# A change to a kernel

A Trainium2 kernel in raw Bass. Each change is traced through the code before it is run; then its result is given, and at the end why.

## The inputs

From the reference program:

~~~python
D_MODEL = 2048
BATCH = 1
SEQ = 256
DEPTH = 1
BRANCH_WIDTH = 1024
N_BRANCHES = 3
BLOCK_Q = 128
NORM_EPS = 1e-6
DA_HEADS = 8
DA_HEAD_DIM = 64
DA_V_DIM = 2 * DA_HEAD_DIM
ML_HEADS = 4
ML_QK_DIM = 128
ML_V_DIM = 256
ML_CONV = 4
ML_CHUNK = 64
ML_QK_WIDTH = 2 * ML_HEADS * ML_QK_DIM
DSA_HEADS = 8
DSA_LATENT = 256
DSA_V_DIM = 128
IDX_HEADS = 16
IDX_DIM = 64
IDX_TOPK_MAX = 256
IN_SPLITS = (
    DA_HEADS * 2 * DA_HEAD_DIM,
    DA_HEADS * 2 * DA_HEAD_DIM,
    DA_HEADS * DA_V_DIM,
    BRANCH_WIDTH,
    ML_QK_WIDTH,
    ML_HEADS * ML_V_DIM,
    2 * ML_HEADS,
    BRANCH_WIDTH,
    BRANCH_WIDTH,
    DSA_HEADS * DSA_LATENT,
    DSA_LATENT,
    IDX_HEADS * IDX_DIM,
    IDX_DIM,
    IDX_HEADS,
    BRANCH_WIDTH,
    N_BRANCHES * D_MODEL,
)
N_IN = sum(IN_SPLITS)
kernel_name = "hybrid_diffattn_mlstm_dsa_gated"
_drawn_inputs = setup_inputs
def setup_inputs(seed: int = 0) -> dict:
    key = jax.random.key(seed)
    ks = jax.random.split(key, 16)
    nrm = jax.random.normal
    f32 = jnp.float32
    x = nrm(ks[0], (BATCH, SEQ, D_MODEL), f32)
    pre_norm_g = 1.0 + 0.02 * nrm(ks[1], (DEPTH, D_MODEL), f32)
    w_in = nrm(ks[2], (DEPTH, D_MODEL, N_IN), f32) * (D_MODEL ** -0.5)
    da_lambda = 0.1 * nrm(ks[3], (DEPTH, 4, DA_HEAD_DIM), f32)
    da_norm_g = 1.0 + 0.02 * nrm(ks[4], (DEPTH, DA_V_DIM), f32)
    ml_conv_w = nrm(ks[5], (DEPTH, ML_CONV, ML_QK_WIDTH), f32) * (ML_CONV ** -0.5)
    ml_conv_b = 0.02 * nrm(ks[6], (DEPTH, ML_QK_WIDTH), f32)
    base = jnp.stack([jnp.zeros((ML_HEADS,), f32), jnp.linspace(3.0, 6.0, ML_HEADS, dtype=f32)])
    ml_gate_b = base[None] + 0.1 * nrm(ks[7], (DEPTH, 2, ML_HEADS), f32)
    ml_norm_g = 1.0 + 0.02 * nrm(ks[8], (DEPTH, ML_V_DIM), f32)
    dsa_kv_norm_g = 1.0 + 0.02 * nrm(ks[9], (DEPTH, DSA_LATENT), f32)
    dsa_ik_norm_g = 1.0 + 0.02 * nrm(ks[10], (DEPTH, IDX_DIM), f32)
    dsa_w_uv = nrm(ks[11], (DEPTH, DSA_HEADS, DSA_LATENT, DSA_V_DIM), f32) * (DSA_LATENT ** -0.5)
    w_branch = nrm(ks[12], (DEPTH, N_BRANCHES, BRANCH_WIDTH, D_MODEL), f32) * (BRANCH_WIDTH ** -0.5)
    w_out = nrm(ks[13], (DEPTH, D_MODEL, D_MODEL), f32) * (D_MODEL ** -0.5)
    post_norm_g = 1.0 + 0.02 * nrm(ks[14], (DEPTH, D_MODEL), f32)
    return {"x": x, "pre_norm_g": pre_norm_g, "w_in": w_in, "da_lambda": da_lambda,
            "da_norm_g": da_norm_g, "ml_conv_w": ml_conv_w, "ml_conv_b": ml_conv_b,
            "ml_gate_b": ml_gate_b, "ml_norm_g": ml_norm_g, "dsa_kv_norm_g": dsa_kv_norm_g,
            "dsa_ik_norm_g": dsa_ik_norm_g, "dsa_w_uv": dsa_w_uv, "w_branch": w_branch,
            "w_out": w_out, "post_norm_g": post_norm_g}
def setup_inputs(seed=0):
    import zlib
    import numpy as np
    out = dict(_drawn_inputs(seed))
    spreads = {}
    factors = {'da_lambda': 8.0,
     'da_norm_g': 4.81,
     'ml_conv_b': 8.0,
     'ml_norm_g': 7.666,
     'dsa_kv_norm_g': 8.0,
     'dsa_ik_norm_g': 3.815,
     'post_norm_g': 3.942}
    for name, (base, spread) in spreads.items():
        noise = np.random.default_rng([zlib.crc32(name.encode()), seed]).standard_normal(out[name].shape)
        drawn = base * np.exp(spread * noise) if base else spread * noise
        out[name] = __import__('jax').numpy.asarray(drawn.astype(out[name].dtype))
    for name, factor in factors.items():
        out[name] = (out[name] * factor).astype(out[name].dtype)
    return out
~~~

## The kernel

This version passes the check below. Parts that the changes do not touch are left out, as marked.

~~~python
import math
from contextlib import ExitStack
import concourse.bass as bass
from concourse import mybir
F32 = mybir.dt.float32
F32R = mybir.dt.float32r
ALU = mybir.AluOpType
ACT = mybir.ActivationFunctionType
AX = mybir.AxisListType
P = 128
D_MODEL = 2048
SEQ = 256
TILES = SEQ // P
KT = D_MODEL // P
WIDTH = 1024
YT = WIDTH // P
# ... lines 17 to 19 left out
DA_HEADS, DA_DIM, DA_V = 8, 64, 128
ML_HEADS, ML_QK, ML_V, ML_CONV = 4, 128, 256, 4
# ... lines 22 to 40 left out
FULL_UNITS = KT // UNIT_KT
HALF_UNITS = YT // UNIT_KT
# ... lines 43 to 48 stand in the diff
    def __init__(self, unit0, group0, turns, units, groups):
        self.unit0, self.group0, self.turns, self.units, self.groups = unit0, group0, turns, units, groups
# ... lines 51 to 61 left out
PB = PA.next(4, 2 * FULL_UNITS, 2)
PC = PB.next(4, 2 * FULL_UNITS, 2)
PAIR_UNITS = FULL_UNITS + HALF_UNITS
PP = [PC.next(4, PAIR_UNITS, 2)]
# ... lines 66 to 78 left out
class Steps:
    def __init__(self, engine, sem):
        self.engine, self.sem, self.base, self.k, self.per, self.i = engine, sem, 0, 0, 0, 0
    def enter(self, i, per):
        self.base, self.i, self.per, self.k = self.base + self.k, i, per, 0
# ... lines 84 to 86 left out
    def step(self, instruction):
        self.k += 1
        instruction.then_inc(self.sem, 1)
        self.engine.wait_ge(self.sem, self.i * self.per + (self.base + self.k))
def build(nc, x, pre_norm_g, w_in, da_lambda, da_norm_g, ml_conv_w, ml_conv_b, ml_gate_b, ml_norm_g,
          dsa_kv_norm_g, dsa_ik_norm_g, dsa_w_uv, w_branch, w_out, post_norm_g, out):
    with ExitStack() as ctx:
        def sb(name, shape, dt=F32):
            return ctx.enter_context(nc.sbuf_tensor(name, shape, dt))
        def sem(name):
            return ctx.enter_context(nc.semaphore(name))
# ... lines 98 to 102 left out
        area0 = sb("area0", [P, TILES, 4096])
        area1 = sb("area1", [P, TILES, 4096])
        yhi = sb("yhi", [P, YT, SEQ], F32R)
        ylo = sb("ylo", [P, YT, SEQ], F32R)
# ... lines 107 to 111 left out
        ident = sb("ident", [P, P])
# ... lines 113 to 118 left out
        ml_g = sb("ml_g", [P, ML_V])
# ... lines 120 to 130 left out
        den, rden = tiny[:, 32:34], tiny[:, 34:36]
        dsa_negmax_c, dsa_sum_c, dsa_rsum_c = tiny[:, 36:38], tiny[:, 38:40], tiny[:, 40:42]
        da_ss = tiny[:, 44:60].rearrange("p (h t) -> p h t", t=TILES)
# ... lines 134 to 140 left out
        gate_wide = bass.AP(tiny, 116, [[168, P], [ML_HEADS, 2], [2 * ML_HEADS, TILES], [1, 32]])
# ... lines 142 to 147 left out
        def view(base, at, *shape):
            n = 1
            for s in shape:
                n *= s
            flat = base[:, at:at + n]
            if len(shape) == 2:
                return flat.rearrange("p (a b) -> p a b", a=shape[0])
            if len(shape) == 3:
                return flat.rearrange("p (a b c) -> p a b c", a=shape[0], b=shape[1])
            return flat
        ya_blk = sb("ya_blk", [P, TILES, 256])
        early = mixed[:, :, :].rearrange("p t n -> p (t n)")
        x_sb = mixed
        da_qk = area0[:, :, 0:2 * WIDTH].rearrange("p t (n w) -> p n t w", n=2)
        da_qkT = view(early, 768, 2, SEQ)
        da_s = view(early, 1280, 2, 3 * P)
        da_a = view(early, 2048, 3 * P)
        da_aT = view(early, 2432, 3 * P)
        da_sig = view(early, 2816, TILES, P)
        da_sq = view(early, 3072, TILES, P)
        ml_qk = area1[:, :, 0:WIDTH].rearrange("p t (a w) -> p a t w", a=2)
        ml_xT = view(early, 3578, 2, ML_CONV - 1 + SEQ)
        ml_cT = view(early, 1030, 2, SEQ)
        ml_sT = view(early, 1542, 2, SEQ)
# ... lines 172 to 177 stand in the diff
        ml_v = view(scratch, 768, TILES, ML_V + 1)
        ml_to = view(scratch, 1282, TILES, ML_V)
        ml_tz = view(scratch, 1794, TILES, ML_V)
        ml_negM = view(scratch, 2306, ML_HEADS, SEQ)
        row_a, row_b, row_c, row_negM = (scratch[0:ML_HEADS, 1282 + SEQ * n:1282 + SEQ * (n + 1)] for n in range(4))
        row_one = scratch[0:ML_HEADS, 768:768 + SEQ]
        gate_rows = view(early, 3584, 2, SEQ)
        rows_T = view(ya_blk[:, 1, :], 0, 2, TILES, 32)
        rows_d = nc.dram_tensor("gate_rows", (ML_HEADS, SEQ), F32, kind="Internal").ap()
        kv_sq = view(area1[:, 1, :], 0, TILES, DSA_LATENT)
        ik_sq = view(area1[:, 1, :], 512, TILES, IDX_DIM)
        ik2 = view(area1[:, 0, :], 512, TILES, 2 * IDX_DIM)
        rows_g = ya_blk[0:KT, 0, 0:P]
        dsa_v = view(area1[:, 0, :], 0, TILES, WIDTH)
        sig = view(area1[:, 1, :], 0, TILES, GROUP)
        prod = view(area1[:, 1, :], 1024, TILES, GROUP)
        room0, room1 = area1[:, 0, 2048:3072], area1[:, 1, 2048:3072]
        iqT = [area0[:, g, 2048:2048 + 4 * SEQ].rearrange("p (j s) -> p j s", j=4) for g in range(2)]
        idx_acc = view(scratch, 2048, 3 * P)
        select = view(scratch, 768, 3 * P)
        idx_relu = view(room1, 0, 2, 3 * P)
        dsa_qT = view(scratch, 2432, 2, SEQ)
        dsa_pT = view(room1, 512, 3 * P)
        dsa_s = view(scratch, 1152, 3 * P)
        dsa_sig = view(scratch, 1536, TILES, P)
        yb_T = [view(room0, 0, 4, SEQ), view(scratch, 768, 4, SEQ)]
        yc_T = view(area0[:, 0, :], 2048, 4, SEQ)
        MERGED_AT = {7: (0,), 8: (1,), 9: (2, 3), 10: (4,), 11: (5,)}
        merged_T = [view(area0[:, c // 2, :], 1024 * (c % 2), 4, SEQ) for c in range(3)]
        out_sb = area0[:, :, 0:D_MODEL]
        x_again = area0[:, :, D_MODEL:2 * D_MODEL]
        post_g = area1[:, 0, D_MODEL:2 * D_MODEL]
        stream = [[ctx.enter_context(nc.psum_tensor(f"stream{g}{t}", [P, GROUP], F32)) for t in range(TILES)]
                  for g in range(2)]
        M = [ctx.enter_context(nc.psum_tensor(f"mixer{n}", [P, GROUP], F32)) for n in range(4)]
# ... lines 213 to 217 left out
        iq_group0 = PC.group0 + 2 * IQ_TURN
# ... lines 219 to 230 left out
        units_done = sem("units_done")
        banks_free = sem("banks_free")
# ... lines 233 to 248 left out
        da_ms, da_std, ya_ready = sem("da_ms"), sem("da_std"), sem("ya_ready")
        rows_stored, rows_spread = sem("rows_stored"), sem("rows_spread")
        rows_squared, cols_spread = sem("rows_squared"), sem("cols_spread")
        ml_fetched, ml_xT_ready = sem("ml_fetched"), sem("ml_xT_ready")
        ml_conv, ml_ts, ml_cT_ready = sem("ml_conv"), sem("ml_ts"), sem("ml_cT_ready")
        ml_arg, ml_exp, ml_E_ready, ml_scores = sem("ml_arg"), sem("ml_exp"), sem("ml_E_ready"), sem("ml_scores")
        ml_w_ready, ml_num, ml_h_ready = sem("ml_w_ready"), sem("ml_num"), sem("ml_h_ready")
# ... lines 256 to 262 stand in the diff
        iq_block, iq_taken = sem("iq_block"), sem("iq_taken")
        idx_scores, idx_relu_ready, idx_added = sem("idx_scores"), sem("idx_relu_ready"), sem("idx_added")
# ... lines 265 to 282 left out
        def _(sp):
            def load_group(units, part, i, k0, source, col, ahead=False, waited=False):
                for u in range(units):
# ... lines 286 to 289 left out
                    sp.dma_start(raw[:, slot, :, :],
                                 source[:, UNIT_KT * u:UNIT_KT * (u + 1), bass.ds(col, GROUP)]
# ... lines 292 to 348 left out
            with sp.Fori(0, 2) as i:
                for g in range(2):
                    load_group(FULL_UNITS, PC, i, g * FULL_UNITS, w_in_d, i * 2 * GROUP + (COL_DSA_Q + g * GROUP))
            for turn, col in ((2, COL_IQ), (3, COL_DSA_Z)):
                for g in range(2):
                    load_group(FULL_UNITS, PC, 0, (2 * turn + g) * FULL_UNITS, w_in_d, col + g * GROUP)
# ... lines 355 to 370 left out
            for i in range(PP[2].turns):
# ... lines 372 to 375 left out
                if i < TILES:
                    sp.wait_ge(ylo_ready, 13)
# ... lines 378 to 387 left out
        def _(pool):
            steps = Steps(pool, pool_step)
            steps.step(nc.gpsimd.memset(ident[:, :], 0.0))
            nc.gpsimd.affine_select(out=ident[:, :], in_=ident[:, :], compare_op=ALU.not_equal, fill=1.0, base=0,
# ... lines 392 to 404 left out
            pool.wait_ge(banks_free, 4 + 2 * PC.group0)
            pool.wait_ge(rows_spread, 16 * ML_HEADS)
            pool.wait_ge(cols_spread, 2)
            conv_cols = cols[:, 0:40].rearrange("p (j a h) -> p a h j", a=2, h=ML_HEADS)
            with pool.Fori(0, PC.turns) as i:
                pool.wait_ge(units_done, PC.unit(i, 0))
                nc.gpsimd.tensor_copy(ml_v[:, :, 0:ML_V], area1[:, :, bass.ds(i * ML_V + WIDTH, ML_V)]
                                      ).then_inc(ml_fetched, 1)
                nc.gpsimd.tensor_copy(conv_h[:, :, :],
                                      conv_cols[:, :, bass.ds(i, 1), :].rearrange("p a h j -> p a (h j)")
                                      ).then_inc(ml_fetched, 1)
                nc.gpsimd.tensor_copy(acol_h, acol[:, :, bass.ds(i, 1)].rearrange("p t h -> p (t h)")
# ... lines 417 to 425 stand in the diff
                                        ALU.mult).then_inc(ml_E_ready, 1)
                pool.wait_ge(ml_h_ready, i * 2 + 4)
# ... lines 428 to 434 stand in the diff
                fetch_iw(p * 2 + (IW0 + 2))
        @block.scalar
        def _(act):
            def round_unit(part, i, k):
# ... lines 439 to 444 left out
                nc.scalar.activation(whi[:, slot, :, 0:width], raw[:, slot, :, 0:width], ACT.Copy
                                     ).then_inc(whi_ready, 1)
            def take_group(part, i, k_end, bank_pair, to, width=GROUP):
                act.wait_ge(units_done, part.unit(i, k_end))
                for t in range(TILES):
                    nc.scalar.activation(to[t], stream[bank_pair][t][:, 0:width], ACT.Copy, scale=rstdx[:, t:t + 1]
# ... lines 451 to 453 left out
            nc.scalar.activation(cols[:, 40:56], M[0][:, 0:KT], ACT.Copy).then_inc(cols_ready, 1)
            act.wait_ge(cols_ready, 1)
            def x_high(k):
                nc.scalar.activation(xhi[:, k, :], x_bank(k)[:, (k % 2) * SEQ:(k % 2 + 1) * SEQ], ACT.Copy,
                                     scale=cols[:, 40 + k:41 + k]).then_inc(xhi_ready, 1)
            def round_half(u, j):
                act.wait_ge(raw_landed[u] if j else half_landed[u], 16)
                nc.scalar.activation(whi[:, u, j, :], raw[:, u, j, :], ACT.Copy
# ... lines 462 to 466 left out
            for b in range(1, 8):
# ... lines 468 to 475 left out
                elif b < 4:
                    round_unit(PA0, 0, b - AHEAD)
            def square_x(t):
                nc.scalar.activation(area1[:, t, 0:D_MODEL], x_sb[:, t, :], ACT.Square,
                                     accum_out=ssx[:, t:t + 1]).then_inc(ssx_ready, 1)
            def take_da(part, i, g, of_turn):
                take_group(part, i, (g + 1) * FULL_UNITS, (part.group0 + g) % 2,
                           [area0[:, t, bass.ds(i * 2 * GROUP + (of_turn * 2 + g) * GROUP, GROUP)]
# ... lines 484 to 519 left out
            nc.scalar.activation(cols[:, 0:40], M[3][:, 0:40], ACT.Copy).then_inc(cols_ready, 1)
            act.wait_ge(row_ready, 2)
            nc.scalar.activation(row_c, row_c, ACT.Exp, scale=-1.0).then_inc(row_act, 1)
            nc.scalar.dma_start(rows_d, row_negM).then_inc(rows_stored, 16)
            def square_o(h):
# ... lines 525 to 527 left out
                for t in range(TILES):
                    nc.scalar.activation(da_sq[:, t, :], area0[:, t, h * P:(h + 1) * P], ACT.Square,
                                         accum_out=da_ss[:, h, t:t + 1]).then_inc(da_squared, 1)
            for i in range(PB.turns):
                for s in range(2):
                    h = i * 2 + s
                    for u in range(FULL_UNITS):
# ... lines 535 to 537 left out
                        if u == 1:
                            nc.scalar.activation(da_sig, area0[:, :, bass.ds(h * P + 3 * WIDTH, P)], ACT.Tanh,
                                                 scale=0.5).then_inc(da_tz, 1)
# ... lines 541 to 548 left out
                        if u == 6:
                            act.wait_ge(da_aT_psum, h + 1)
                            nc.scalar.activation(da_aT, M[3][:, 0:3 * P], ACT.Copy).then_inc(da_aT_ready, 1)
                    take_group(PB, i, (s + 1) * FULL_UNITS, (PB.group0 + s) % 2,
                               [area1[:, t, bass.ds(i * 2 * GROUP + s * GROUP, GROUP)] for t in range(TILES)])
# ... lines 554 to 562 stand in the diff
                        act.wait_ge(ml_arg, i * 2 + 2)
                        nc.scalar.activation(ml_E, ml_E, ACT.Exp).then_inc(ml_exp, 1)
                    if v == 11:
                        act.wait_ge(ml_gated, i + 1)
                        nc.scalar.activation(ml_to, area1[:, :, bass.ds(i * ML_V + 2 * WIDTH, ML_V)], ACT.Tanh,
# ... lines 568 to 573 stand in the diff
                        for t in range(TILES):
# ... lines 575 to 593 stand in the diff
                act.wait_ge(units_done, part.unit(i, FULL_UNITS))
                act.wait_ge(prod_ready, i * 2 + (2 * n0 + 2))
                for t in range(TILES):
                    nc.scalar.activation(sig[:, t, :], stream[part.group0 % 2][t][:, :], ACT.Tanh,
                                         scale=half_rstdx[:, t:t + 1]).then_inc(gate_tanh, 1)
# ... lines 599 to 612 left out
            nc.scalar.activation(chi[:, :, :], cT, ACT.Copy).then_inc(chi_ready, 1)
# ... lines 614 to 618 left out
            def round_y(b, turned):
                nc.scalar.activation(yhi[:, 2 * b:2 * b + 2, :], turned, ACT.Copy).then_inc(yhi_ready, 1)
# ... lines 621 to 623 left out
            for g in range(2):
                round_unit(PV, 0, g)
                act.wait_ge(units_done, PV.unit0 + g + 1)
                for t in range(TILES):
                    nc.scalar.activation(dsa_v[:, t, g * GROUP:(g + 1) * GROUP], stream[(PV.group0 + g) % 2][t][:, :],
                                         ACT.Copy).then_inc(v_taken, 1)
            with act.Fori(0, PP[1].turns) as i:
                for v in range(PAIR_UNITS):
# ... lines 632 to 634 left out
                    if u == 2:
# ... lines 636 to 641 left out
                        nc.scalar.activation(dsa_sig, area0[:, :, bass.ds(h * P + 3 * WIDTH, P)], ACT.Tanh,
                                             scale=0.5).then_inc(dsa_tz, 1)
                    if u == 3:
                        act.wait_ge(dsa_pT_psum, h + 1)
                        nc.scalar.activation(dsa_pT, M[2][:, 0:3 * P], ACT.Copy).then_inc(dsa_pT_ready, 1)
                    if v == FULL_UNITS - 1:
                        gates(PP[1], i, 4)
            def merged_high(b):
# ... lines 650 to 655 left out
                nc.scalar.activation(xhi[:, 2 * b:2 * b + 2, :], turned, ACT.Copy).then_inc(merged_hi, 1)
# ... lines 657 to 699 left out
        def _(dve):
            steps = Steps(dve, dve_step)
            def turn_block(to, of, n):
                p, c = n // 4, n % 4
                return nc.vector.transpose(to[c * 32:(c + 1) * 32, :, :, p * 32:(p + 1) * 32],
                                           of[p * 32:(p + 1) * 32, :, :, c * 32:(c + 1) * 32])
            def split_unit(part, i, k):
# ... lines 707 to 710 left out
                nc.vector.tensor_tensor(wlo[:, slot, :, 0:width], raw[:, slot, :, 0:width],
                                        whi[:, slot, :, 0:width].bitcast(F32), ALU.subtract).then_inc(wlo_ready, 1)
# ... lines 713 to 715 left out
            nc.vector.memset(spare[2], 0.0).then_inc(ml_h_ready, 2)
            nc.vector.memset(spare[3], 0.0).then_inc(ml_gated, 1)
            nc.vector.memset(spare[4], 0.0).then_inc(ylo_ready, 1)
# ... lines 719 to 723 left out
            def x_low(k):
                dve.wait_ge(xhi_ready, k + 1)
                nc.vector.scalar_tensor_tensor(xlo[:, k, :], x_bank(k)[:, (k % 2) * SEQ:(k % 2 + 1) * SEQ],
                                               cols[:, 40 + k:41 + k], xhi[:, k, :].bitcast(F32),
                                               ALU.mult, ALU.subtract).then_inc(xlo_ready, 1)
            def split_half(u, j):
                dve.wait_ge(whi_ready if j else half_whi, u + 1)
                nc.vector.tensor_tensor(wlo[:, u, j, :], raw[:, u, j, :], whi[:, u, j, :].bitcast(F32),
                                        ALU.subtract).then_inc(wlo_ready if j else half_wlo, 1)
# ... lines 733 to 751 left out
            nc.vector.reciprocal(rstdx, rstdx).then_inc(rstdx_ready, 1)
# ... lines 753 to 758 left out
            for v in range(2 * FULL_UNITS):
# ... lines 760 to 783 left out
                if v == 3:
# ... lines 785 to 793 left out
                    nc.vector.scalar_tensor_tensor(gate_in[:, :, ML_HEADS:], gate_in[:, :, ML_HEADS:], 0.0, forget_t,
                                                   ALU.min, ALU.subtract).then_inc(kv_normed, 1)
# ... lines 796 to 806 left out
            def turn_qk(h, blocks):
                if h == 0:
                    dve.wait_ge(banks_free, 4 + 2 * PA.group0)
                for n in blocks:
                    last = turn_block(da_qkT.rearrange("p n (t s) -> p n t s", t=TILES),
# ... lines 812 to 814 left out
            def turn_prep(n):
# ... lines 816 to 819 left out
                turn_block(cT.rearrange("p c (t s) -> p c t s", t=TILES),
# ... lines 821 to 840 left out
            steps.step(nc.vector.tensor_tensor(row_a, gate_rows[0:ML_HEADS, 0, :], row_c, ALU.subtract))
# ... lines 842 to 844 left out
            def turn_ml(i, blocks):
# ... lines 846 to 849 left out
                for n in blocks:
                    last = turn_block(ml_xT[:, :, ML_CONV - 1:].rearrange("p a (t s) -> p a t s", t=TILES),
# ... lines 852 to 855 left out
            for i in range(PB.turns):
                steps.enter(0, 2 * 7)
                for s in range(2):
                    h = i * 2 + s
                    for u in range(FULL_UNITS):
                        split_unit(PB, i, s * FULL_UNITS + u)
                        if u == 0 and h == DA_HEADS - 1:
# ... lines 863 to 869 left out
                        if u in (3, 5, 6) and h == DA_HEADS - 1:
                            turn_ml(0, {3: range(6), 5: range(6, 11), 6: range(11, 16)}[u])
                        if u == 3 and h == DA_HEADS - 1:
                            dve.wait_ge(rows_squared, 1)
                            for n, to in enumerate((acol, guard)):
                                nc.vector.tensor_copy(to, rows_T[:, n, :, 0:ML_HEADS]).then_inc(cols_spread, 1)
                        if u in (3, 5, 6) and h < DA_HEADS - 1:
                            turn_qk(h + 1, {3: range(6), 5: range(6, 11), 6: range(11, 16)}[u])
                        if u == 1:
                            dve.wait_ge(da_tz, h + 1)
                            z = area0[:, :, bass.ds(h * P + 3 * WIDTH, P)]
# ... lines 881 to 892 left out
                        if u == 4:
                            dve.wait_ge(da_exp, h * 4 + 4)
                            steps.step(nc.vector.reciprocal(da_rsum_c, da_sum_c))
# ... lines 896 to 903 left out
                        if u == 7:
                            dve.wait_ge(da_av, h + 1)
                            nc.vector.tensor_copy(area0[:, :, h * P:(h + 1) * P],
# ... lines 907 to 909 left out
            dve.wait_ge(da_squared, TILES * DA_HEADS)
            nc.vector.tensor_scalar(da_ss, da_ss, 1.0 / DA_V, EPS, ALU.mult, ALU.add).then_inc(da_ms, 1)
# ... lines 912 to 923 stand in the diff
            def take_iq(g):
                for j in range(4):
                    if j < 3:
                        dve.wait_ge(iq_block, 3 * g + j + 1)
                    else:
                        dve.wait_ge(units_done, PC.unit(IQ_TURN, (g + 1) * FULL_UNITS))
                    nc.vector.tensor_reduce(iqT[g][:, j, TOPK:], iq_banks[j][:, 0:2 * LATE].rearrange("p (a s) -> p s a", a=2),
                                            AX.X, ALU.add).then_inc(iq_taken, 1)
                nc.vector.memset(spare[0], 0.0).then_inc(banks_free, TILES)
# ... lines 933 to 938 stand in the diff
                        dve.wait_ge(ml_xT_ready, i + 1)
                        dve.wait_ge(ml_fetched, i * 4 + 4)
# ... lines 941 to 952 left out
                    if v == 3:
                        nc.vector.tensor_scalar(ml_E[:, 0:SEQ], ml_negM[:, bass.ds(i, 1), :].rearrange("p h s -> p (h s)"),
# ... lines 955 to 966 stand in the diff
                                                       ).then_inc(ml_cT_ready, 1)
                        if take:
# ... lines 969 to 975 left out
                    if v == 11:
                        dve.wait_ge(ml_num, i + 1)
                        for t in range(TILES):
                            total = M[2 + t][:, ML_V:ML_V + 1]
                            steps.step(nc.vector.tensor_scalar(den[:, t:t + 1], total, -1.0, guard_h[:, t:t + 1],
# ... lines 981 to 991 stand in the diff
                        steps.step(nc.vector.scalar_tensor_tensor(ml_to, ml_to, 1.0, z, ALU.add, ALU.mult))
                        steps.step(nc.vector.scalar_tensor_tensor(ml_tz, ml_tz, 1.0, ml_to, ALU.add, ALU.mult))
                        nc.vector.tensor_tensor(z, ml_tz, ml_g[:, :].unsqueeze(1).broadcast_to([P, TILES, ML_V]),
                                                ALU.mult).then_inc(ml_gated, 1)
# ... lines 996 to 1002 stand in the diff
            nc.vector.tensor_scalar(ml_ss, ml_ss, 1.0 / ML_V, EPS, ALU.mult, ALU.add).then_inc(ml_ms, 1)
            dve.wait_ge(ml_std, 1)
            steps.step(nc.vector.reciprocal(ml_ss, ml_ss))
            steps.step(nc.vector.tensor_scalar(ml_ss, ml_ss, 0.125, None, ALU.mult))
            for h in range(ML_HEADS):
                for t in range(TILES):
# ... lines 1009 to 1014 stand in the diff
                dve.wait_ge(gate_tanh, i * 2 + (2 * n0 + 4))
                for t in range(TILES):
                    columns = mixed[:, t, bass.ds(i * GROUP, GROUP)]
# ... lines 1018 to 1020 left out
                if n0:
                    for t in range(TILES):
                        dve.wait_ge(prod_ready, i * 2 + (2 * n0 + t + 3))
                        columns = mixed[:, t, bass.ds(i * GROUP, GROUP)]
                        nc.vector.tensor_tensor(columns, columns, prod[:, t, :], ALU.add).then_inc(mixed_added, 1)
            def turn_yb(n):
                c = n // 16
                last = turn_block(yb_T[c].rearrange("p k (t s) -> p k t s", t=TILES),
                                  area1[:, :, 3 * WIDTH + c * 512:3 * WIDTH + (c + 1) * 512].rearrange(
# ... lines 1030 to 1053 left out
            nc.vector.tensor_tensor(clo[:, :, :], cT, chi[:, :, :].bitcast(F32), ALU.subtract).then_inc(clo_ready, 1)
            rounds = TOPK // 8 // (PP[0].turns - IDX_TURNS)
            def turn_q(h, blocks):
                if h == 0:
                    dve.wait_ge(banks_free, 4 + 2 * (PC.group0 + 4))
                for n in blocks:
                    last = turn_block(dsa_qT.rearrange("p k (t s) -> p k t s", t=TILES),
                                      area0[:, :, h * DSA_LATENT:(h + 1) * DSA_LATENT].rearrange(
# ... lines 1062 to 1066 left out
            for i in range(IDX_TURNS, PP[0].turns):
                steps.enter(0, 2 * rounds)
# ... lines 1069 to 1092 left out
            def split_y(b, turned, rounded):
                dve.wait_ge(yhi_ready, rounded)
                nc.vector.tensor_tensor(ylo[:, 2 * b:2 * b + 2, :], turned, yhi[:, 2 * b:2 * b + 2, :].bitcast(F32),
                                        ALU.subtract).then_inc(ylo_ready, 1)
# ... lines 1097 to 1100 left out
            dve.wait_ge(ylo_ready, 9)
# ... lines 1102 to 1104 left out
            def turn_yc(n):
                if n == 0:
                    dve.wait_ge(dsa_y, 1 + TILES * DSA_HEADS // 2)
                last = turn_block(yc_T.rearrange("p k (t s) -> p k t s", t=TILES),
                                  area0[:, :, 3 * WIDTH:3 * WIDTH + 512].rearrange("p t (k d) -> p k t d", d=P), n)
                if n == 15:
                    last.then_inc(y_turned, 2)
            for i in range(PP[1].turns):
                steps.enter(0, 2 * 4)
# ... lines 1114 to 1166 left out
            def merged_low(b):
# ... lines 1168 to 1170 left out
                nc.vector.tensor_tensor(xlo[:, 2 * b:2 * b + 2, :], turned,
                                        xhi[:, 2 * b:2 * b + 2, :].bitcast(F32), ALU.subtract).then_inc(merged_lo, 1)
# ... lines 1173 to 1202 left out
            for t in range(TILES):
                take_out(ROW_OUT - 1, t)
                dve.wait_ge(out_std, t + 1)
                nc.vector.reciprocal(rstdo[:, t:t + 1], rstdo[:, t:t + 1]).then_inc(rstdo_ready, 1)
# ... lines 1207 to 1214 left out
        def _(pe):
# ... lines 1216 to 1245 left out
            nc.tensor.transpose(M[0][:, 0:KT], rows_g[:, :], ident[0:KT, 0:KT]).then_inc(cols_turned, 1)
            keep_busy(5)
            def turn_x(b):
# ... lines 1249 to 1253 left out
                for j in range(2):
                    for t in range(TILES):
                        kt = 2 * b + j
                        last = nc.tensor.transpose(x_bank(kt)[:, j * SEQ + t * P:j * SEQ + (t + 1) * P],
                                                   x_sb[:, t, kt * P:(kt + 1) * P], ident[:, :])
# ... lines 1259 to 1284 left out
            nc.tensor.transpose(M[3][:, 0:40], rows[:, :], ident[0:40, 0:40]).then_inc(conv_turned, 1)
            with pe.Fori(0, PB.turns) as i:
                for s in range(2):
                    h = i * 2 + s
                    open_banks(PB, i, s)
                    for u in range(FULL_UNITS):
# ... lines 1291 to 1301 left out
                        if u == 6:
                            pe.wait_ge(da_attn, h * 2 + 2)
                            for b in range(3):
                                last = nc.tensor.transpose(M[3][:, b * P:(b + 1) * P], da_a[:, b * P:(b + 1) * P],
                                                           ident[:, :])
                            last.then_inc(da_aT_psum, 1)
                        if u == 7:
# ... lines 1309 to 1311 left out
                            values = bass.ds(h * P + 2 * WIDTH, P)
                            nc.tensor.matmul(M[0][:, 0:P], da_aT[:, 0:P], area0[:, 0, values], start=True, stop=True)
                            for t in range(TILES):
                                last = nc.tensor.matmul(M[0][:, P:2 * P], da_aT[:, (1 + t) * P:(2 + t) * P],
                                                        area0[:, t, values], start=(t == 0), stop=(t == 1))
                            last.then_inc(da_av, 1)
            def project_iq(v, blocks):
                g, u = v // FULL_UNITS, v % FULL_UNITS
                slot = (PC.unit0 + v) % RING
                pe.wait_ge(wlo_ready, PC.unit(IQ_TURN, v) + 1)
                for j in blocks:
                    if u == 0:
                        if g == 1:
                            pe.wait_ge(iq_taken, j + 1)
                        elif j % 2 == 0:
# ... lines 1327 to 1346 left out
            def mlstm_turn(i):
                for v in range(2 * FULL_UNITS):
                    g, u = v // FULL_UNITS, v % FULL_UNITS
                    if i is IQ_TURN:
                        if u in (0, FULL_UNITS - 2):
                            project_iq_pair(v)
                        elif u not in (1, FULL_UNITS - 1):
                            project_iq(v, range(4))
                    else:
                        if u == 0:
                            if i is IQ_TURN + 1:
# ... lines 1358 to 1371 stand in the diff
                        nc.tensor.matmul(M[1][:, SEQ:3 * P], ml_cT[:, 1, P:], ml_cT[:, 0, P:], start=True, stop=True
                                         ).then_inc(ml_scores, 1)
# ... lines 1374 to 1380 stand in the diff
                        nc.tensor.matmul(M[3][:, 0:n], ml_w[:, 2 * P:], ml_v[:, 1, :], start=False, stop=True
                                         ).then_inc(ml_num, 1)
            with pe.Fori(0, IQ_TURN) as i:
                mlstm_turn(i)
            mlstm_turn(IQ_TURN)
            mlstm_turn(IQ_TURN + 1)
# ... lines 1387 to 1390 left out
            def branch_units(part, i, v, n0, ylo_count):
                if v == FULL_UNITS:
                    pe.wait_ge(prod_ready, i * 2 + (2 * n0 + 2))
                    pe.wait_ge(banks_free, 4 + 2 * PP[0].group0)
                    pe.wait_ge(ylo_ready, ylo_count)
                multiply(part, i, v, v - FULL_UNITS, HALF_UNITS, (part.group0 + 1) % 2, yhi, ylo)
            pe.wait_ge(banks_free, 4 + 2 * (PP[0].group0 - 1))
            pe.wait_ge(iq_taken, 8)
            pe.wait_ge(ml_h_ready, 2 + TILES * ML_HEADS)
# ... lines 1400 to 1429 left out
            with pe.Fori(0, PP[1].turns) as i:
                for v in range(PAIR_UNITS):
# ... lines 1432 to 1437 left out
                    if u == 1:
                        pe.wait_ge(ylo_ready, 9)
# ... lines 1440 to 1445 left out
                    if u == 3:
                        pe.wait_ge(dsa_exp, h * 2 + 2)
                        for b in range(3):
                            last = nc.tensor.transpose(M[2][:, b * P:(b + 1) * P], dsa_s[:, b * P:(b + 1) * P],
                                                       ident[:, :])
                        last.then_inc(dsa_pT_psum, 1)
                    if u == 4:
# ... lines 1453 to 1455 left out
                        of_head = bass.ds(h * P, P)
# ... lines 1457 to 1461 left out
            def turn_merged(b):
                for j in range(2):
                    for t in range(TILES):
                        kt = 2 * b + j
                        last = nc.tensor.transpose(M[b % 4][:, j * SEQ + t * P:j * SEQ + (t + 1) * P],
                                                   mixed[:, t, kt * P:(kt + 1) * P], ident[:, :])
                last.then_inc(merged_psum, 1)
            def pair_turn(i, first):
                for v in range(PAIR_UNITS):
# ... lines 1471 to 1474 left out
                    if first and v == 0:
                        pe.wait_ge(dsa_y, 1 + TILES * DSA_HEADS)
                        for b in range(2, 4):
                            for j in range(2):
                                for t in range(TILES):
                                    kt = 2 * b + j
                                    last = nc.tensor.transpose(M[b][:, j * SEQ + t * P:j * SEQ + (t + 1) * P],
                                                               area0[:, t, 3 * WIDTH + kt * P:3 * WIDTH + (kt + 1) * P],
# ... lines 1483 to 1529 left out
~~~

## The check

Each version is built for the chip and then run in the instruction-level simulator with its race detector on. The run must end, and the outputs must be finite and agree with the reference within bounds. A version can fail by a data race, a semaphore race, a deadlock, NaN or inf, wrong values, a read of memory that it has not written, or a refusal by the build. The simulator fills memory that was never written with NaN and refuses most reads of bytes that still belong to an earlier tile.

## Change 1, to the kernel above

~~~diff
--- before.py
+++ after.py
@@ -43,6 +43,11 @@
 IDX_TURNS = 2
 IQ_TURN = 2
 LATE = SEQ - TOPK
+YA_TURNED = {(0, v): range(2 * v - 16, 2 * v - 14) for v in range(8, 16)}
+YA_TURNED.update({(1, v): range(2 * v, 2 * v + 2) for v in range(8, 16)})
+YA_TURNED.update({(3, 8 + n): range(32 + sum((4, 4, 4, 2, 2, 4, 6, 6)[:n]), 32 + sum((4, 4, 4, 2, 2, 4, 6, 6)[:n + 1]))
+                  for n in range(8)})
+YA_ROUNDED = {(1, 1): 0, (2, 1): 1, (3, 14): 2}
 MASKED = -1e38
 TAKEN = -3e38
 class Part:
@@ -172,6 +177,8 @@
         ml_E = view(early, 2054, 3 * P)
         ml_w = view(early, 2438, 3 * P)
         ml_sq = view(early, 0, TILES, ML_V)
+        ya_T = [ya_blk[:, :, :].rearrange("p t (a b) -> p (t a b)", a=2)[:, :].rearrange("p (k s) -> p k s", k=2),
+                view(early, 512, 2, SEQ)]
         c_sb = view(area1[:, 0, :], 0, TILES, DSA_LATENT)
         cT = view(scratch, 0, 2, SEQ)
         ikT = view(scratch, 512, SEQ)
@@ -256,7 +263,7 @@
         ml_squared = sem("ml_squared")
         ml_toz, ml_gated = sem("ml_toz"), sem("ml_gated")
         ml_ms, ml_std, yb_ready = sem("ml_ms"), sem("ml_std"), sem("yb_ready")
-        ya_fetched, ya_psum = sem("ya_fetched"), sem("ya_psum")
+        ya_turned, ml_rden = sem("ya_turned"), sem("ml_rden")
         y_turned, yhi_ready, ylo_ready = sem("y_turned"), sem("yhi_ready"), sem("ylo_ready")
         gate_tanh, prod_ready, mixed_added, iw_fetched = (sem("gate_tanh"), sem("prod_ready"), sem("mixed_added"),
                                                           sem("iw_fetched"))
@@ -417,9 +424,6 @@
                                       ).then_inc(ml_fetched, 1)
                 nc.gpsimd.tensor_copy(guard_h, guard[:, :, bass.ds(i, 1)].rearrange("p t h -> p (t h)")
                                       ).then_inc(ml_fetched, 1)
-                pool.wait_ge(ya_ready, TILES * DA_HEADS)
-                nc.gpsimd.tensor_copy(ya_blk[:, :, :], area0[:, :, bass.ds(i * 256 + 3 * WIDTH, 256)]
-                                      ).then_inc(ya_fetched, 1)
                 pool.wait_ge(ml_exp, i + 1)
                 diagonals = ml_E.rearrange("p (c n) -> p c n", n=P)[:, 0:3:2, :]
                 nc.gpsimd.tensor_tensor(diagonals, diagonals, upper[:, :].unsqueeze(1).broadcast_to([P, 2, P]),
@@ -428,7 +432,6 @@
             def fetch_iw(at):
                 nc.gpsimd.tensor_copy(iw_pair, small[:, :, bass.ds(at, 2)]).then_inc(iw_fetched, 1)
             pool.wait_ge(banks_free, 4 + 2 * (PC.group0 + 6))
-            pool.wait_ge(ya_psum, PC.turns)
             fetch_iw(IW0)
             with pool.Fori(0, IDX_HEADS // 2 - 1) as p:
                 pool.wait_ge(idx_added, p * 4 + 5)
@@ -554,9 +557,14 @@
             square_o(DA_HEADS - 1)
             act.wait_ge(da_ms, 1)
             nc.scalar.activation(da_ss, da_ss, ACT.Sqrt).then_inc(da_std, 1)
+            def round_ya(b):
+                act.wait_ge(ya_turned, b + 1)
+                nc.scalar.activation(yhi[:, 2 * b:2 * b + 2, :], ya_T[b % 2], ACT.Copy).then_inc(yhi_ready, 1)
             def mlstm_turn(i, take):
                 for v in range(2 * FULL_UNITS):
                     round_unit(PC, i, v)
+                    if (i, v) in YA_ROUNDED:
+                        round_ya(YA_ROUNDED[i, v])
                     if v == 4:
                         act.wait_ge(ml_conv, i + 1)
                         nc.scalar.activation(ml_sT, ml_cT, ACT.Tanh, scale=0.5).then_inc(ml_ts, 1)
@@ -568,6 +576,12 @@
                                              scale=0.5).then_inc(ml_toz, 1)
                         nc.scalar.activation(ml_tz, area1[:, :, bass.ds(i * ML_V + 3 * WIDTH, ML_V)], ACT.Tanh,
                                              scale=0.5).then_inc(ml_toz, 1)
+                    if v == 12:
+                        act.wait_ge(ml_rden, i + 1)
+                        for t in range(TILES):
+                            nc.scalar.activation(area1[:, t, WIDTH + i * ML_V:WIDTH + (i + 1) * ML_V],
+                                                 M[2 + t][:, 0:ML_V], ACT.Copy, scale=rden[:, t:t + 1]
+                                                 ).then_inc(ml_h_ready, 1)
                     if v == 13:
                         if i > 0:
                             act.wait_ge(ml_squared, i * TILES)
@@ -575,19 +589,16 @@
                             act.wait_ge(ml_h_ready, i * 2 + t + 3)
                             nc.scalar.activation(ml_sq[:, t, :], area1[:, t, WIDTH + i * ML_V:WIDTH + (i + 1) * ML_V],
                                                  ACT.Square, accum_out=ml_ss[:, i, t:t + 1]).then_inc(ml_squared, 1)
-                    if v == 3:
-                        act.wait_ge(ya_psum, i + 1)
-                        nc.scalar.activation(yhi[:, bass.ds(i * 2, 2), :],
-                                             M[2][:, :].rearrange("p (k s) -> p k s", k=2), ACT.Copy
-                                             ).then_inc(yhi_ready, 1)
                     if take and v in (FULL_UNITS - 1, 2 * FULL_UNITS - 1):
                         g = v // FULL_UNITS
+                        act.wait_ge(ya_ready, TILES * DA_HEADS // 2 * (g + 1))
                         take_group(PC, i, (g + 1) * FULL_UNITS, (PC.group0 + g) % 2,
                                    [area0[:, t, bass.ds(i * 2 * GROUP + g * GROUP, GROUP)] for t in range(TILES)])
             for i in range(IQ_TURN):
                 mlstm_turn(i, True)
             mlstm_turn(IQ_TURN, False)
             mlstm_turn(IQ_TURN + 1, True)
+            round_ya(3)
             act.wait_ge(ml_ms, 1)
             nc.scalar.activation(ml_ss, ml_ss, ACT.Sqrt).then_inc(ml_std, 1)
             def gates(part, i, n0):
@@ -912,12 +923,29 @@
             dve.wait_ge(da_std, 1)
             steps.step(nc.vector.reciprocal(da_ss, da_ss))
             steps.step(nc.vector.tensor_scalar(da_ss, da_ss, 0.25 * (1.0 - LAM_INIT), None, ALU.mult))
-            for h in range(DA_HEADS):
-                for t in range(TILES):
-                    z = area0[:, t, 3 * WIDTH + h * P:3 * WIDTH + (h + 1) * P]
-                    nc.vector.scalar_tensor_tensor(z, area0[:, t, h * P:(h + 1) * P], da_ss[:, h, t:t + 1], z,
-                                                   ALU.mult, ALU.mult).then_inc(ya_ready, 1)
-            dve.wait_ge(ya_ready, TILES * DA_HEADS)
+            def scale_o(heads):
+                for h in heads:
+                    for t in range(TILES):
+                        z = area0[:, t, 3 * WIDTH + h * P:3 * WIDTH + (h + 1) * P]
+                        nc.vector.scalar_tensor_tensor(z, area0[:, t, h * P:(h + 1) * P], da_ss[:, h, t:t + 1], z,
+                                                       ALU.mult, ALU.mult).then_inc(ya_ready, 1)
+            def turn_ya(n):
+                b = n // 16
+                if n % 16 == 0:
+                    dve.wait_ge(ya_ready, TILES * DA_HEADS)
+                    if b == 0:
+                        dve.wait_ge(cols_spread, 2)
+                    elif b > 1:
+                        dve.wait_ge(ylo_ready, b)
+                last = turn_block(ya_T[b % 2].rearrange("p k (t s) -> p k t s", t=TILES),
+                                  area0[:, :, 3 * WIDTH + b * 256:3 * WIDTH + (b + 1) * 256].rearrange(
+                                      "p t (k d) -> p k t d", d=P), n % 16)
+                if n % 16 == 15:
+                    last.then_inc(ya_turned, 1)
+            def split_ya(b):
+                dve.wait_ge(yhi_ready, b + 1)
+                nc.vector.tensor_tensor(ylo[:, 2 * b:2 * b + 2, :], ya_T[b % 2], yhi[:, 2 * b:2 * b + 2, :].bitcast(F32),
+                                        ALU.subtract).then_inc(ylo_ready, 1)
             nc.vector.memset(ml_xT[:, :, 0:ML_CONV - 1], 0.0)
             steps.step(nc.vector.memset(ml_v[:, :, ML_V:ML_V + 1], 1.0))
             dve.wait_ge(rows_spread, 16 * ML_HEADS)
@@ -933,6 +961,13 @@
             def mlstm_turn(i, take):
                 for v in range(2 * FULL_UNITS):
                     split_unit(PC, i, v)
+                    if i == 0 and v < DA_HEADS:
+                        scale_o((v,))
+                    if (i, v) in YA_ROUNDED:
+                        split_ya(YA_ROUNDED[i, v])
+                    if (i, v) in YA_TURNED:
+                        for n in YA_TURNED[i, v]:
+                            turn_ya(n)
                     if take and v == 2 * FULL_UNITS - 3:
                         take_iq(1)
                     if v == 2:
@@ -955,12 +990,6 @@
                                                 acol_h[:, 0:1], 0.0, ALU.add, ALU.min).then_inc(ml_arg, 1)
                         nc.vector.tensor_scalar(ml_E[:, SEQ:], ml_negM[:, bass.ds(i, 1), P:].rearrange("p h s -> p (h s)"),
                                                 acol_h[:, 1:2], 0.0, ALU.add, ALU.min).then_inc(ml_arg, 1)
-                        dve.wait_ge(ya_psum, i + 1)
-                        dve.wait_ge(yhi_ready, i + 1)
-                        nc.vector.tensor_tensor(ylo[:, bass.ds(i * 2, 2), :],
-                                                M[2][:, :].rearrange("p (k s) -> p k s", k=2),
-                                                yhi[:, bass.ds(i * 2, 2), :].bitcast(F32), ALU.subtract
-                                                ).then_inc(ylo_ready, 1)
                     if v == 5:
                         dve.wait_ge(ml_ts, i + 1)
                         nc.vector.scalar_tensor_tensor(ml_cT, ml_sT, 1.0, ml_cT, ALU.add, ALU.mult
@@ -981,11 +1010,7 @@
                                                                ALU.mult, ALU.max))
                             steps.step(nc.vector.tensor_scalar(den[:, t:t + 1], total, den[:, t:t + 1], None,
                                                                ALU.max))
-                        steps.step(nc.vector.reciprocal(rden, den))
-                        for t in range(TILES):
-                            nc.vector.tensor_scalar(area1[:, t, WIDTH + i * ML_V:WIDTH + (i + 1) * ML_V],
-                                                    M[2 + t][:, 0:ML_V], rden[:, t:t + 1], None,
-                                                    ALU.mult).then_inc(ml_h_ready, 1)
+                        nc.vector.reciprocal(rden, den).then_inc(ml_rden, 1)
                     if v == (14 if take else 12):
                         dve.wait_ge(ml_toz, i * 2 + 2)
                         z = area1[:, :, bass.ds(i * ML_V + 3 * WIDTH, ML_V)]
@@ -996,7 +1021,7 @@
                     if i < PC.turns - 1 and v >= FULL_UNITS:
                         turn_ml(i + 1, range(2 * (v - FULL_UNITS), 2 * (v - FULL_UNITS) + 2))
             for i in range(PC.turns):
-                steps.enter(0, 10)
+                steps.enter(0, 9)
                 mlstm_turn(i, i == IQ_TURN)
                 steps.leave(1)
             dve.wait_ge(ml_squared, TILES * ML_HEADS)
@@ -1009,6 +1034,7 @@
                     z = area1[:, t, 3 * WIDTH + h * ML_V:3 * WIDTH + (h + 1) * ML_V]
                     nc.vector.scalar_tensor_tensor(z, area1[:, t, WIDTH + h * ML_V:WIDTH + (h + 1) * ML_V],
                                                    ml_ss[:, h, t:t + 1], z, ALU.mult, ALU.mult).then_inc(yb_ready, 1)
+            split_ya(3)
             dve.wait_ge(yb_ready, ML_HEADS * TILES)
             def gate_branch(part, i, n0):
                 dve.wait_ge(units_done, part.unit(i, PAIR_UNITS))
@@ -1358,14 +1384,6 @@
                                 pe.wait_ge(iq_taken, 6 + 2 * g)
                             open_banks(PC, i, g)
                         multiply(PC, i, v, u, FULL_UNITS, (PC.group0 + g) % 2, xhi, xlo)
-                    if v == 3:
-                        pe.wait_ge(ya_fetched, i + 1)
-                        pe.wait_ge(ml_h_ready, i * 2 + 2)
-                        for j in range(2):
-                            for t in range(TILES):
-                                last = nc.tensor.transpose(M[2][:, j * SEQ + t * P:j * SEQ + (t + 1) * P],
-                                                           ya_blk[:, t, j * P:(j + 1) * P], ident[:, :])
-                        last.then_inc(ya_psum, 1)
                     if v == 7:
                         pe.wait_ge(ml_cT_ready, i + 1)
                         nc.tensor.matmul(M[1][:, 0:SEQ], ml_cT[:, 1, 0:P], ml_cT[:, 0, :], start=True, stop=True)
@@ -1374,7 +1392,7 @@
                     if v == 10:
                         pe.wait_ge(ml_w_ready, i + 1)
                         pe.wait_ge(ml_fetched, i * 4 + 1)
-                        pe.wait_ge(ylo_ready, i + 2)
+                        pe.wait_ge(ml_h_ready, i * 2 + 2)
                         n = ML_V + 1
                         nc.tensor.matmul(M[2][:, 0:n], ml_w[:, 0:P], ml_v[:, 0, :], start=True, stop=True)
                         nc.tensor.matmul(M[3][:, 0:n], ml_w[:, P:2 * P], ml_v[:, 0, :], start=True, stop=False)
~~~

### Trace

1. The hunks in order:
- Tables: `YA_TURNED` and `YA_ROUNDED`, keyed by (turn, v).
- Views: `ya_T[0]` over all of `ya_blk`, and `ya_T[1]` over `early` 512 to 1023.
- Semaphores: `ya_fetched`, `ya_psum` go; `ya_turned`, `ml_rden` come.
- Pool: the copy of area0 into `ya_blk` and the `ya_psum` wait go.
- ACT: `round_ya`; scaling of M[2], M[3] by `rden` at v == 12; the old rounding from M[2] goes; a `ya_ready` wait before `take_group`; `round_ya(3)` after the turns.
- DVE: `scale_o`, `turn_ya`, `split_ya`; calls inside the turns; the old split goes; the reciprocal now increments `ml_rden`; 9 steps instead of 10; `split_ya(3)` late.
- PE: the transposes into M[2] go; v == 10 waits on `ml_h_ready` instead of `ylo_ready`.

2. Tables by hand. Turn 0, v 8 to 15: blocks 0 to 15, b = 0. Turn 1, v 8 to 15: blocks 16 to 31, b = 1. Turn 3: 32-35, 36-39, 40-43, 44-45, 46-47 at v = 8 to 12 (b = 2), then 48-51 at v = 13, 52-57 at v = 14, 58-63 at v = 15 (b = 3). Every block occurs once. `ya_turned` reaches 1 at (0,15), 2 at (1,15), 3 at (3,12), 4 at (3,15).

3. Are the rounds and splits reachable? ACT waits for 1 at (1,1), 2 at (2,1), 3 at (3,14) and 4 after the loop. DVE reaches each increment needing only `whi` units that ACT rounded earlier. `split_ya(b)` waits `yhi_ready` of b + 1, which ACT gives at the same key, after its `round_unit`. No cycle. `ylo_ready` starts at 1 from `spare[4]` and ends these turns at 5, as in the old scheme, so the later counts 9 and 13 keep their base.

4. Reuse of the two buffers. b = 2 overwrites `ya_T[0]` after `ylo_ready` >= 2, which is `split_ya(0)`; that split had waited for ACT's rounding. b = 3 waits for 3, given by `split_ya(1)`. Both closed. `ya_T[0]` also covers `rows_T` and `rows_g`; `cols_spread` 2 follows the reads of `rows_T`, and PE's read of `rows_g` precedes the whole x phase. `ya_T[1]` overlaps `da_qkT` (768 to 1279); DVE waited `da_av` for head 7, which follows PE's score reads on its in-order queue. It stops at 1023, below `ml_cT` at 1030, and starts at 512, where `ml_sq` ends. The later writes to those columns of `mixed` are DVE's own, after `split_ya(3)`, which waited `yhi_ready` 4.

5. The `rden` change. The `den` steps each wait for completion, then `nc.vector.reciprocal(rden, den).then_inc(ml_rden, 1)`, and ACT waits `ml_rden` i + 1. DVE has finished reading M[2], M[3] by then, and PE's next write there waits `ml_h_ready` i * 2 + 2, which is the initial 2 at i = 0 and ACT's two reads per turn later. No bank has two engines at once. Next turn's `rden` write follows `ml_num`, hence PE's wait, hence ACT's reads. An ACT copy with a [P,1] scale from PSUM to SBUF is the form already used by `take_group`. Ten step calls less one: the reciprocal's removed step takes the per-turn count from 10 to 9, matching `steps.enter(0, 9)`.

6. ACT writes h over area1 WIDTH + i * 256, which Pool copied to `ml_v`. DVE waited `ml_fetched` i * 4 + 4, and ACT waits `ml_rden` from DVE after that. Pool still increments four times per turn. The final DVE reads of h follow `ml_squared` 8, and each square waited `ml_h_ready`. Closed.

7. Do takes in turn 0 overwrite o before `scale_o` reads it? g = 0 writes columns 0 to 511, heads 0 to 3, after `ya_ready` 8; g = 1 writes 512 to 1023 after 16. `scale_o` runs head v at turn 0, v = 0 to 7, in that order. ACT at v = 7 needs DVE only through v = 3. Closed, with no cycle.

8. Where else does a take land? The destination is `bass.ds(i * 2 * GROUP + g * GROUP, GROUP)`, GROUP 512. At i = 3: g = 0 writes 3072 to 3583 at v = 7, g = 1 writes 3584 to 4095 at v = 15. That is 3 * WIDTH upward, the same bytes `turn_ya` reads: b at 3072 + 256 * b.

9. g = 0 covers b = 0 and 1. ACT waited `ya_turned` 2 at (2,1). Ordered.

10. g = 1 covers b = 2 and 3. b = 2 is covered by `ya_turned` 3 at (3,14). For b = 3, ACT's take at (3,15) waits only `ya_ready` 16, met since turn 0, and `units_done` of unit(3,16). PE can finish unit 15 once `wlo_ready` shows the split of unit 15. DVE's order at v = 15 is `split_unit(PC, i, v)` first, then `turn_ya` for 58 to 63. Blocks 48 to 57 come before that split, so the chain DVE, PE, ACT orders them. Blocks 58 to 63 come after it.

11. Does something else order those six? Their only increment is `ya_turned` on block 63, and ACT waits for 4 in `round_ya(3)`, which stands after `mlstm_turn(IQ_TURN + 1, True)` and so after the take. PE at v = 15 has no other printed wait on DVE. The `ml_h_ready` waits at v = 13 are fed by ACT itself.

12. Do the bytes meet? Block 58 is n % 16 = 10: p = 2, c = 2, reading partitions 64 to 95, both t, columns 3840 + k * 128 + 64 to 95. Block 63 reads partitions 96 to 127. The take writes all partitions of 3584 to 4095 for each t. They overlap. PE's matmuls for unit 15 may in practice outlast six small transposes, but that is time, not a semaphore; the engines synchronize only through semaphores, as the Trainium skill's architecture overview says. The old path had this order: Pool's copy of turn 3 gave `ya_fetched` 4, which PE awaited at v == 3, before `units_done` of the take.

13. Weighing. Counts, buffer reuse, the PSUM handover and step totals close; no deadlock and no unwritten read is found. The one fault is ACT's write of area0 3584 to 4095 at (3,15) against DVE's reads of blocks 58 to 63, unordered on every schedule. Values would probably be right under usual timing, so the forecast is that the race detector reports it first.

Verdict before the run: it fails with a data race (chance of passing: 8 in 100).

### Result

The version failed with a data race.

~~~text
RaceCondition: Single-core race (core 0)
WRITE(area0) without proper synchronization with prior op READ(area0) which is DVE instruction #771, but this WRITE is only synchronized with DVE instructions through #766.
Prior Instruction I-4118 : DVE StreamTranspose wait:S[ylo_ready]>=3 out=[dt.float32@mixed_set+512:[[4096, 32], [128, 4], [1, 32]]] in=[dt.float32@area0_set+3840:[[8192, 32], [128, 2], [4096, 2], [1, 32]]] 
Current Instruction I-2204 : ACT Activation wait:S[units_done]>=200 out=[dt.float32@area0_set+3584:[[8192, 128], [1, 512]]] in=[dt.float32@stream00_set:[[512, 128], [1, 512]], 0, dt.float32@tiny_set+2:[[168, 128], [1, 1]], 0] func=ActivationFunctionType.Copy  update:S[banks_free]++1
~~~

## Trying a fix

Steps 10 and 11 found it: ACT #I-2204 writes area0+3584 unordered against buffer 3's transposes. The message widens it: DVE #771, reading +3840, is block 48, so all sixteen are uncovered. ACT must see `ya_turned` 4 before that take; the wait belongs there.

~~~diff
--- before.py
+++ after.py
@@ -593,4 +593,6 @@
                         g = v // FULL_UNITS
                         act.wait_ge(ya_ready, TILES * DA_HEADS // 2 * (g + 1))
+                        if i == PC.turns - 1:
+                            act.wait_ge(ya_turned, 2 * (g + 1))
                         take_group(PC, i, (g + 1) * FULL_UNITS, (PC.group0 + g) % 2,
                                    [area0[:, t, bass.ds(i * 2 * GROUP + g * GROUP, GROUP)] for t in range(TILES)])
~~~

In turn 3 the takes now follow counts 2 and 4, so every block reading columns 3072 to 4095 has completed. DVE's block 63 needs only ACT's rounding at v = 15, issued before the take, and `split_ya(3)` comes after the turns, so no cycle shows. Later takes and counts stay unchanged. Left-out lines of `split_unit`, or another overlap hidden behind this race, remain the risk; both look small. Chance of passing: 87 in 100.

The patched version passed the check.

The run confirms that the wait cures the race; the patched version was not run on a chip. It gives up overlap between the last take and the transposes. The count 2 at g = 0 adds no order, since ACT had it at (2,1). "DVE's block 63 needs only ACT's rounding at v = 15" is false: on the way DVE also waits `ml_ts`, `ml_num` and `ml_toz`.

## Why change 1 failed

The rule is the one in the Trainium skill's architecture overview: engines synchronize only through semaphores. A wait that says data was produced, here `ya_ready`, met since turn 0, says nothing about later reads of it. Before the change those reads were Pool's copy into `ya_blk`, counted by `ya_fetched`, which PE awaited before it could finish the take's units.

The detector credits no path through PE to these reads; why is not printed, since `multiply` and most of `split_unit` are left out. Blocks 58 to 63 follow the printed split call at v = 15, so nothing printed orders them before the take, and a chip could turn overwritten columns (not run).

The trace in hindsight. The forecast before the first run was right. Steps 8, 10 and 11 decided it: the take's bytes are those of b = 2 and b = 3, and `ya_turned` 4 was awaited only after the take.

Step 10 is contradicted by the message: "so the chain DVE, PE, ACT orders them" fails for block 48, inside the supposedly ordered 48 to 57. The claim rested on left-out code. Step 13, which limits the one fault to blocks 58 to 63, falls with it.

Step 3, "ends these turns at 5", is false: three splits give 4, and `split_ya(3)` makes 5 afterwards. Its "needing only `whi` units that ACT rounded earlier" is false too: on the way DVE also waits `ml_ts` at v = 5, `ml_num` at v = 11 and `ml_toz` in each turn. The patched version ran to its end, so its "No cycle" stands.

The patched version's pass supports the closed checks on deadlock, counts and buffer reuse.

To carry over. When a staging copy is removed so that readers work from the original buffer, find the next writer of those bytes and check that it is ordered after the last reader, by its own wait or through a chain of waits on other engines. A wait on the increment that says the data was produced does not give that order.
